# A change to a kernel

A Trainium2 kernel in Tile. Each change is traced through the code before it is run; then its result is given, and at the end why.

## The inputs

From the reference program:

~~~python
D_MODEL = 1024
BATCH = 1
SEQ = 512
DEPTH = 2
N_MIXERS = 4
DN_ALPHA = (2.0 * DEPTH) ** 0.25
DN_BETA = (8.0 * DEPTH) ** -0.25
LN_EPS = 1e-5
GDN_HEADS = 8
GDN_DK = D_MODEL // GDN_HEADS
GDN_DV = D_MODEL // GDN_HEADS
GDN_CONV = 4
GDN_CHUNK = 64
RET_HEADS = 4
RET_DK = D_MODEL // RET_HEADS
RET_DV = 2 * D_MODEL // RET_HEADS
RET_CHUNK = 128
RET_ROPE_BASE = 10000.0
GMLP_CHUNK = 128
GMLP_WIDTH = 2 * D_MODEL
GMLP_GROUPS = 8
SB_HEADS = 16
SB_DH = D_MODEL // SB_HEADS
SB_BLOCK = 128
FFN_HIDDEN = ((8 * D_MODEL // 3 + 255) // 256) * 256
FFN_CONV = 3
F32 = jnp.float32
DEPTH_2 = 1
HG_HEADS = 4
HG_HD = 128
HG_WIDTH = HG_HEADS * HG_HD
HG_CHUNK = 64
NSA_HEADS = 8
NSA_KV_HEADS = 2
NSA_HD = 64
NSA_GROUP = NSA_HEADS // NSA_KV_HEADS
NSA_WIDTH = NSA_HEADS * NSA_HD
NSA_KV_WIDTH = NSA_KV_HEADS * NSA_HD
N_BRANCH = 3
CMP_BLOCK = 32
CMP_STRIDE = 16
CMP_HIDDEN = 256
SLC_BLOCK = 64
SLC_TOPK = 16
SLC_Q_CHUNK = 64
WIN = 512
WIN_Q_BLOCK = 128
ROPE_DIM = NSA_HD // 4
def setup_inputs(seed=0):
    out = dict(first_inputs(seed))
    for name, value in second_inputs(seed + 1).items():
        if name != "x":
            out[name + "_2"] = value
    return out
def setup_inputs(seed=0):
    import zlib
    import numpy as np
    out = dict(_drawn_inputs(seed))
    spreads = {}
    factors = {'cond_b': 8.0,
     'ada_b': 4.429,
     'ffn_conv_b': 8.0,
     'gdn_norm_w': 8.0,
     'norm1_g_2': 6.833,
     'hg_norm_g_2': 22.073,
     'q_norm_g_2': 93.804,
     'k_norm_g_2': 30.593,
     'pe_cmp_2': 200.0,
     'norm2_g_2': 20.198,
     'conv_b_2': 20.775}
    for name, (base, spread) in spreads.items():
        noise = np.random.default_rng([zlib.crc32(name.encode()), seed]).standard_normal(out[name].shape)
        drawn = base * np.exp(spread * noise) if base else spread * noise
        out[name] = __import__('jax').numpy.asarray(drawn.astype(out[name].dtype))
    for name, factor in factors.items():
        out[name] = (out[name] * factor).astype(out[name].dtype)
    return out
~~~

## The kernel

This version passes the check below. Parts that the changes do not touch are left out, as marked.

~~~python
import math
from contextlib import ExitStack
from functools import partial
from itertools import chain, product
import numpy as np
import concourse.bass as bass
import concourse.tile as tile
from concourse import mybir
from concourse._compat import with_exitstack
import concourse._compat as _compat
def _warn_once_fixed(msg, *args, **kwargs):
    kwargs.pop("level", None)
# ... lines 13 to 23 left out
OP = mybir.AluOpType
AX = mybir.AxisListType
PSUM = bass.MemoryType.PSUM
P = 128
T = 512
D = 1024
# ... lines 30 to 105 left out
def kernel_body(ctx: ExitStack, tc: tile.TileContext, a, out: bass.AP):
    nc = tc.nc
    SP = nc.sync
    strict = [False]
# ... lines 110 to 125 left out
    V, A, G, PE = [Engine(e) for e in (nc.vector, nc.scalar, nc.gpsimd, nc.tensor)]
# ... lines 127 to 129 left out
    cpool = ctx.enter_context(tc.tile_pool(name="cpool", bufs=1))
    wpool = ctx.enter_context(tc.tile_pool(name="wpool", bufs=1))
    apool = ctx.enter_context(tc.tile_pool(name="apool", bufs=1))
    tpool = ctx.enter_context(tc.tile_pool(name="tpool", bufs=1))
    psum = ctx.enter_context(tc.tile_pool(name="psum", bufs=1, space=PSUM))
    table = [None, None, [], None, None, None, None, None]
    SETS = {AF.Exp: "natural_log_exp_and_others", AF.Ln: "natural_log_exp_and_others", AF.Silu: "silu_and_others",
            AF.Sin: "silu_and_others"}
    def act(o, i, func, **kw):
        name = SETS.get(func)
        if name is None:
            return A.activation(o, i, func, **kw)
        use_set(name)
        r = A.activation(o, i, func, **kw)
        nosync(r, table[1])
        table[2].append(r)
        return r
# ... lines 147 to 152 left out
    UK = 2
    NA, NZ, NB, NT, NQ, NS = 48, 8, 3, 6, 10, 12
    def at(dt=F32, name="at"):
        return apool.tile([P, T], dt, name=name, tag="a", bufs=NA)
# ... lines 157 to 160 left out
    def tt(name="tt"):
        return tpool.tile([P, T], F32, name=name, tag="t", bufs=NT)
    def qt(name="qt", dt=F32):
        return tpool.tile([P, P], dt, name=name, tag="q", bufs=NQ)
    def sm(name="sm", n=64):
        return tpool.tile([P, 64], F32, name=name, tag="s", bufs=NS)[:, :n]
# ... lines 167 to 178 left out
        t_ = cpool.tile([P, n], F32, name="c_" + name)
# ... lines 180 to 196 left out
    ones = cpool.tile([P, P], F32, name="ones")
# ... lines 198 to 204 left out
        t_ = cpool.tile([P, 1], F32, name=name)
# ... lines 206 to 209 left out
    for half, src in ((0, vec), (1, vecb)):
# ... lines 211 to 219 left out
        raw = wpool.tile([P, UK, 256], F32, name="wr", tag="wr", bufs=4)[:, :nk]
# ... lines 221 to 247 left out
        PE.matmul(ps, w[0], h[0], start=first, stop=False)
        PE.matmul(ps, w[0], h[1], start=False, stop=False)
# ... lines 250 to 257 left out
        for _ in dense_gen(*args, **kw):
            pass
    later = []
    ALL, HALF = slice(0, T), [slice(0, T // 2), slice(T // 2, T)]
    def dense_gen(hs, src, groups, evac, feed=None, split_last=False, late_low=False, mid=None):
# ... lines 263 to 265 left out
        def products(k, cells, ts=ALL, own=False):
# ... lines 267 to 328 left out
    def dense_tm(hs, src, cols, evac, feed=None):
        kt = len(hs) if feed is None else 8
        ps = [psp("mmt") if feed and i in (1, 2) else mmp("mmt") for i in range(4)]
        for k0 in range(0, kt, UK):
# ... lines 333 to 353 left out
    def split(src, pool=None, names=("hh", "hl")):
# ... lines 355 to 357 left out
        table[5] = V.tensor_sub(lo, src, hi)
        return hi, lo
    def affine_split(src, ca, cb, eng=None):
        hi, lo = at(F32R, "hh"), at(F32R, "hl")
        f = tt("hf")
        if eng is A:
            act(f, src, AF.Identity, bias=cb, scale=ca)
        else:
            V.tensor_scalar(f, src, ca, cb, op0=OP.mult, op1=OP.add)
        act(hi, src, AF.Identity, bias=cb, scale=ca)
        table[3] = V.tensor_sub(lo, f, hi)
        return hi, lo
    first = []
    def feed_split(hs, k0, src, ca, cb, half=None, inner=()):
        if k0:
            for j in (k0, k0 + 1):
                hs.append(affine_split(src(j), ca(j), cb(j), A if j % 2 >= 2 else None))
            return
        if half == 0:
            first[:] = [[at(F32R, "hh") for _ in range(2)], [at(F32R, "hl") for _ in range(2)]]
            hs += list(zip(*first))
        ts = HALF[half]
        his, los = [[x[:, ts] for x in f] for f in first]
        f = tt("hf")
        fs = [f[:, t_] for t_ in HALF]
        x0 = src(0, ts)
        table[4] = V.tensor_scalar(his[0], x0, ca(0), cb(0), op0=OP.mult, op1=OP.add)
        for f in inner[:1]:
            f()
        V.tensor_scalar(fs[0], x0, ca(0), cb(0), op0=OP.mult, op1=OP.add)
        V.tensor_sub(los[0], fs[0], his[0])
        x1 = src(1, ts)
        table[7] = act(his[1], x1, AF.Identity, bias=cb(1), scale=ca(1))
        for f in inner[1:]:
            f()
        V.tensor_scalar(fs[1], x1, ca(1), cb(1), op0=OP.mult, op1=OP.add)
        table[3] = V.tensor_sub(los[1], fs[1], his[1])
    def rsqrt_newton(dst, y0, v, eps, tmp):
        V.scalar_tensor_tensor(tmp, y0, -0.5, y0, op0=OP.mult, op1=OP.mult)
        V.scalar_tensor_tensor(tmp, v, eps, tmp, op0=OP.add, op1=OP.mult)
        V.scalar_tensor_tensor(dst, tmp, 1.5, y0, op0=OP.add, op1=OP.mult)
    X = cpool.tile([P, 8, T], F32, name="X")
# ... lines 400 to 403 left out
    def rows_to_cols(ps, nblk, dst, bias, nq=4):
        sb = tt("rowsb")
        act(sb[:, :nblk * P], ps[:, :nblk * P], AF.Copy)
# ... lines 407 to 409 left out
        V.tensor_tensor(dst.rearrange("p (q b) -> p b q", b=nblk),
                        pt[:, :nblk * P].rearrange("p (b r) -> p b r", b=nblk)[:, :, 0:P:P // nq],
                        bias.rearrange("p (q b) -> p b q", b=nblk), op=OP.add)
    pc = psp("pc")
    for k in range(8):
        if k < 3:
            cw = bt(name="cw")
        elif k < 5:
# ... lines 418 to 421 left out
        else:
            cw = [zt(name="cw") for _ in range(2)]
            for hf in range(2):
                SP.dma_start(cw[hf], a["cond_w"][k * P:(k + 1) * P, hf * T:(hf + 1) * T])
        ck = col("c", k).to_broadcast([P, 32])
# ... lines 427 to 433 left out
    def first_loads(b):
        for k in range(8):
            aws[b, k] = at(name="aw")
            SP.dma_start(aws[b, k].rearrange("p (u n) -> p u n", u=2),
                         a["ada_w"][0, k * P:(k + 1) * P, :2 * D].rearrange("p (u n) -> p u n", u=2)[
# ... lines 439 to 448 left out
    def first_x(b):
        for k in (2 * b, 2 * b + 1):
# ... lines 451 to 455 left out
            act(X[:, k], px, AF.Copy)
        if b:
            acc = aws[b, 0]
            nosync(V.tensor_scalar(acc, acc, ecol[:, 0:1], None, op0=OP.mult), table[3])
            for k in range(1, 8):
                V.scalar_tensor_tensor(acc, aws[b, k], ecol[:, k:k + 1], acc, op0=OP.mult, op1=OP.add)
    def first_sum(b):
        pa = psp("pa")
        for k in range(1 if b else 8):
            for u in range(2):
                PE.matmul(pa[64 * u:64 * u + 64, :256],
                          ones[:, :64] if b else ecol[:, k:k + 1].to_broadcast([P, 64]),
# ... lines 468 to 470 left out
        act(aws[b][:, :256], pa[:, :256], AF.Copy)
    def first_rows(b, hs):
# ... lines 473 to 480 left out
        for k in (2 * b, 2 * b + 1):
            hs.append(affine_split(X[:, k], sc1[:, k:k + 1], mod[0][:, k:k + 1]))
    sc1 = sm("sc1", 8)
    jobs, late, done, cnt, pace = [], [], [], [0], [1, None]
    def paced(ins):
        if pace[1] is not None:
# ... lines 487 to 489 left out
    def ada_jobs(w, e, m, bname, vecs):
        for v in vecs:
            for n in (2 * v, 2 * v + 1):
                acc = []
                for k0 in range(0, 8, 2):
                    jobs.append((w, e, m, bname, n, k0, acc))
    def ada_step():
        if jobs:
# ... lines 498 to 500 left out
            late.append((jobs.pop(0), aw))
        if len(late) > 1 or (late and not jobs):
            (w, e, m, bname, n, k0, acc), aw = late.pop(0)
            if k0 == 0:
                acc.append(wpool.tile([P, T], F32, name="adacc", tag="adacc", bufs=2))
# ... lines 506 to 509 left out
            if k0 == 6:
                done.append(acc[0])
                if n % 2:
                    v, ps = n // 2, psp("pad")
                    for j in range(8):
                        PE.matmul(ps[:, j:j + 1], done[j // 4][:, j % 4 * P:j % 4 * P + P], ones[:, :1], start=True,
                                  stop=True)
                    V.tensor_tensor(m[:, v * 8:(v + 1) * 8], ps[:, :8], col(bname, v * 8, 8), op=OP.add)
                    done.clear()
    def tick():
        if quiet[0]:
            return
        cnt[0] += 1
        if cnt[0] % pace[0] == 0:
            ada_step()
    def ada_finish():
        while jobs or late:
            ada_step()
    def out_x():
        for i in range(4):
            for hf in range(2):
                po = psp("po")
                for k in range(4):
                    PE.transpose(po[:, k * P:(k + 1) * P], X[:, hf * 4 + k, i * P:(i + 1) * P], ident)
                ob = tt("ob")
                if hf:
                    V.tensor_copy(ob, po)
                else:
                    act(ob, po, AF.Copy)
                SP.dma_start(out[0, i * P:(i + 1) * P, hf * T:(hf + 1) * T], ob)
    def plus1(dst, src):
        V.tensor_scalar(dst, src, 1.0, None, op0=OP.add)
    def residual_norm(hs, src, gcol, more=None):
        s1, s2, m0 = tt("s1"), tt("s2"), tt("m0")
        st = {}
        def square(j, ts=ALL):
            if ts.start == 0:
                st[j] = s2 if j == 0 else tt("sq")
            act(st[j][:, ts], X[:, j, ts], AF.Square)
            return st[j]
        def shift():
            pm = psp("pm")
            PE.matmul(pm, ones, s1, start=True, stop=True)
            act(m0, pm, AF.Copy, scale=1.0 / 512)
            for i in range(4, 8):
                G.tensor_tensor(X[:, i], X[:, i], m0, op=OP.subtract)
        def squares(i):
            if i == 0:
                V.scalar_tensor_tensor(s1, m0, -4.0, s1, op0=OP.mult, op1=OP.add)
# ... lines 559 to 565 stand in the diff
            for ts in HALF:
                p = st["p", ts.start] = psp("pst").rearrange("p (a t) -> p a t", a=2)
                PE.matmul(p[:, 0], ones, s1[:, ts], start=True, stop=False)
                PE.matmul(p[:, 1], ones, s2[:, ts], start=False, stop=False)
        def evac(j, ps, ts=ALL):
            if ts.start and j == 6:
# ... lines 572 to 577 stand in the diff
            elif j in (2, 3, 4, 5):
                G.tensor_tensor(s1, s1, X[:, j], op=OP.add)
            if j == 3:
                later.append([1, shift])
                for i in range(4):
                    later.append([2 + i, partial(squares, i)])
            if j < 4:
                return
            sq = square(j, ts)
            if j in (4, 5):
                V.tensor_add(s2, s2, sq)
            if j == 5:
                later.append([2, sums])
            if j > 5:
# ... lines 592 to 601 stand in the diff
        def central(half):
            ts = HALF[half]
            if not half:
                for t_, n in ((dl, "dl"), (var, "var"), (y0, "y0")):
                    t_.append(tt(n))
                d2.append(st[7])
                z.append(st[6])
            p = st["p", ts.start]
            act(d2[0][:, ts], p[:, 0], AF.Square, scale=1.0 / D)
            act(dl[0][:, ts], p[:, 0], AF.Copy, scale=1.0 / D)
        def start(half):
            ts = HALF[half]
            p = st["p", ts.start]
            V.scalar_tensor_tensor(var[0][:, ts], p[:, 1], 1.0 / D, d2[0][:, ts], op0=OP.mult, op1=OP.subtract)
            act(y0[0][:, ts], var[0][:, ts], AF.Ln, bias=eps_l)
            if half:
                sub(G, 0, ts)
                sub(G, 1, ts)
        def sub(eng, j, ts):
            eng.tensor_tensor(X[:, j, ts], X[:, j, ts], dl[0][:, ts], op=OP.subtract)
        def estimate(half):
            ts = HALF[half]
            y, t_ = y0[0][:, ts], d2[0][:, ts]
            r = act(y, y, AF.Exp, scale=-0.5)
# ... lines 626 to 638 stand in the diff
            if not more:
                V.scalar_tensor_tensor(X[:, 0, ts], t_, 1.5, z[0][:, ts], op0=OP.add, op1=OP.mult)
        def final(half):
            ts = HALF[half]
            y, t_ = y0[0][:, ts], d2[0][:, ts]
            V.scalar_tensor_tensor(y, t_, 1.5, y, op0=OP.add, op1=OP.mult)
            if not half:
                sub(G, 3, ts)
                return
            for j in (2, 3):
                sub(G, j, ts)
            for j in range(4, 8):
                sub(G, j, ALL)
        dense_fm(hs, src, [[(g * 256, g)] for g in range(4)], evac, split_last=True)
        return (central, start, estimate, improve, final), y0[0], dl[0]
    def gain_cols(l, s):
        g1 = sm("g1", 8)
        V.tensor_scalar(g1, mod[l][:, s * 8:s * 8 + 8], 1.0 / ALPHA, 1.0 / ALPHA, op0=OP.mult, op1=OP.add)
        return g1
    def after_norm(norm, l, which, ml, sc, sh):
        (sums, start, estimate, improve, final), y0, _ = norm
        o = (2 * l + which) * 8
        g, b = col("ln_g", o, 8), col("ln_b", o, 8)
        ca, cb = sm("ca", 8), sm("cb", 8)
        V.scalar_tensor_tensor(ca, mod[ml][:, sc * 8:sc * 8 + 8], 1.0, g, op0=OP.add, op1=OP.mult)
        V.scalar_tensor_tensor(cb, mod[ml][:, sc * 8:sc * 8 + 8], 1.0, b, op0=OP.add, op1=OP.mult)
        V.tensor_add(cb, cb, mod[ml][:, sh * 8:sh * 8 + 8])
        def affine():
            for j in range(8):
                r = G.tensor_scalar(X[:, j], X[:, j], g[:, j:j + 1], b[:, j:j + 1], op0=OP.mult, op1=OP.add)
                nosync(r, table[3])
        def scaled(j, ts=ALL):
            if j == 0:
                improve(ts.start > 0)
                return X[:, j, ts]
            if j == 1:
                final(ts.start > 0)
            r = V.tensor_mul(X[:, j, ts], X[:, j, ts], y0[:, ts])
            if j > 1:
                nosync(r, table[4])
            return X[:, j, ts]
        hs = []
        def feed(k0, half=None):
            if k0 == 0:
                strict[0] = 2
                if half:
                    estimate(1)
            feed_split(hs, k0, scaled, lambda j: ca[:, j:j + 1], lambda j: cb[:, j:j + 1], half,
                       () if half else (partial(sums, 1), partial(start, 1)))
            strict[0] = False
# ... lines 689 to 691 left out
    def conv(ps, dst, taps, bias=None):
        K = len(taps)
        if bias is None:
            act(dst, ps, AF.Identity, scale=taps[K - 1])
        else:
            act(dst, ps, AF.Identity, scale=taps[K - 1], bias=bias)
# ... lines 698 to 700 left out
    def ffn(l, hs, feed, more=None, aside=None):
        gate = {}
        hid, hidb = {}, {}
        def ev(tag, ps):
# ... lines 705 to 711 left out
            def u1():
# ... lines 713 to 718 left out
                hid[j] = split(gate[j], (at, lambda *_: hl), ("uh", "ul"))
# ... lines 720 to 726 left out
        g2 = gain_cols(l, 5)
        return residual_norm([hid[j] for j in range(22)], a["ffn_down"][l], g2, more)
    def gdn(hs, feed, mid):
# ... lines 730 to 739 left out
        def ev(tag, ps):
# ... lines 741 to 744 left out
            st = {}
            def s0():
                st["a"] = tt("gacc")
                conv(ps, st["a"], taps((8, 0, 16)[kind] + h))
            def s1():
                acc = d = st["a"]
# ... lines 751 to 754 left out
                st["pt"] = transposed(d)
            def s2():
                pt = st["pt"]
# ... lines 758 to 767 left out
        dense_fm(hs, w, [[(1024, 0), (1280, 1), (1536, 2)], [(1792, 3)]], ev, feed, mid=mid)
        pab = mmp("pab")
        for k0 in range(0, 8, 4):
            abw = wpool.tile([P, UK, 256], F32, name="wr", tag="wr", bufs=4).rearrange(
                "p a b -> p (a b)").rearrange("p (k n) -> p k n", k=4)
# ... lines 773 to 782 left out
        act(par[:16, 2:3], par[:16, 1:2], AF.Exp)
        V.tensor_scalar(par[:16, 2:3], par[:16, 2:3], -1.0, None, op0=OP.mult)
        u, e1, sp = tt("abu"), tt("abe"), tt("abs")
        act(u[:16], pab[:16], AF.Identity, bias=par[:16, 0:1], scale=misc[:16, 0:1])
        V.scalar_tensor_tensor(e1[:16], u[:16], -1.0, u[:16], op0=OP.mult, op1=OP.min)
        act(e1[:16], e1[:16], AF.Exp)
        act(e1[:16], e1[:16], AF.Ln, bias=1.0)
# ... lines 790 to 804 left out
        act(beta, lb, AF.Exp)
        act(egc, gc, AF.Exp)
# ... lines 807 to 809 left out
        act(eglast, glast, AF.Exp)
        rr = cpool.tile([P, 64], F32, name="rr")
        rk, rq = rr[:, :32], rr[:, 32:]
        def l2norm(o):
            ln = sm("lnr", 32)
            act(ln, ssq[:, o:o + 32], AF.Ln, bias=eps_r)
            V.tensor_scalar(ln, ln, -0.5, None, op0=OP.mult)
            y0, tm = sm("y0", 32), sm("tm", 32)
            act(y0, ln, AF.Exp)
            rsqrt_newton(rr[:, o:o + 32], y0, ssq[:, o:o + 32], eps_r, tm)
# ... lines 820 to 823 left out
        act(brg, row1, AF.Exp)
        V.tensor_scalar(brg, brg, -1.0, None, op0=OP.mult)
        V.tensor_sub(kdec, glast, gc)
        act(kdec, kdec, AF.Exp)
        V.tensor_mul(kdec, kdec, rk)
        rc = qt("rc")
        for i, v in enumerate((row1, gc)):
# ... lines 831 to 840 left out
        def decayed(h, lhs, rhs, roff, dst):
# ... lines 842 to 848 left out
            for c in range(4):
                cs = slice(c * P, c * P + P)
                PE.matmul(pk[:, cs], lhs[:, cs], rhs[:, cs], start=True, stop=True)
            for c in range(4):
                j = h * 4 + c
                cs = slice(c * P, c * P + P)
# ... lines 855 to 891 left out
        def four(f, lhs, rhs):
            pq = psp("pq")
            for c in range(4):
                cs = slice(c * P, c * P + P)
# ... lines 896 to 927 left out
        S = [Sg[:, h * P:(h + 1) * P] for h in range(8)]
# ... lines 929 to 932 left out
        def gated_norm(c):
            cs = slice(c * P, c * P + P)
            ro, tm = sm("ro", 8), sm("rtm", 8)
# ... lines 936 to 955 left out
            def gated(h):
                def f():
# ... lines 958 to 960 left out
                    if c == 3:
                        res.append(split(zT[h]))
# ... lines 963 to 966 left out
        def step(c, h):
            cs, j, h0 = slice(c * P, c * P + P), h * 4 + c, h // 4 * 4
            d = {}
            def s0():
                if h == h0 and c < 3:
                    pk = psp("pkt")
                    for u in range(h0, h0 + 4):
                        PE.transpose(pk[:, (u - h0) * P:(u - h0 + 1) * P], kT[u][:, cs], ident)
                    kts[c, h0] = tt("kt")
                    act(kts[c, h0], pk, AF.Copy)
# ... lines 977 to 982 left out
                p1, p2 = mmp("sc1"), psp("sc2")
                d["p"] = [p1[:, :P], p1[:, P:2 * P], p1[:, 2 * P:3 * P], p2[:, :P], p2[:, P:2 * P]]
                if c == 0:
                    d["rp"] = vt[h][:, cs]
                else:
                    ro_ = kts["r", h0]
                    PE.matmul(d["p"][0], kT[h][:, cs], S[h], start=True, stop=True)
                    PE.matmul(d["p"][3], qT[h][:, cs], S[h], start=True, stop=True)
                    d["rp"], d["oi"] = ro_[:, 0, h - h0], ro_[:, 1, h - h0]
                    V.scalar_tensor_tensor(d["rp"], d["p"][0], brg[:, j:j + 1], vt[h][:, cs], op0=OP.mult, op1=OP.add)
                    act(d["oi"], d["p"][3], AF.Copy, scale=egc[:, j:j + 1])
            def s1():
                PE.matmul(d["p"][1], VT[h][:, cs], d["rp"], start=True, stop=True)
# ... lines 996 to 999 left out
                act(d["vn"], d["p"][1], AF.Copy)
            def s2():
                if c < 3:
                    PE.matmul(d["p"][2], kts[c, h0][:, (h - h0) * P:(h - h0 + 1) * P], d["vs"], start=True, stop=True)
                    if c == 0:
                        V.tensor_copy(S[h], d["p"][2])
                    else:
                        V.scalar_tensor_tensor(S[h], S[h], eglast[:, j:j + 1], d["p"][2], op0=OP.mult, op1=OP.add)
                PE.matmul(d["p"][4], Aq[h][:, cs], d["vn"], start=True, stop=True)
                if c == 0:
                    act(O[c, h], d["p"][4], AF.Copy)
# ... lines 1011 to 1016 left out
        strict[0] = True
        norms = []
        for t in range(len(steps) + 2):
# ... lines 1020 to 1026 left out
            if t >= 9 and (t - 9) % 8 == 0:
                norms.append(gated_norm((t - 9) // 8))
# ... lines 1029 to 1032 left out
        strict[0] = False
        return res
    def retention(hs, feed):
# ... lines 1036 to 1039 left out
        gam = [bt(name="gam") for _ in range(2)]
# ... lines 1041 to 1043 left out
        R, held = {}, {}
        def ev_qk(j, ps):
# ... lines 1046 to 1048 left out
            p1, p2 = held.pop(j - 1), held.pop(j)
            d1, d2 = at(name="rq1"), at(name="rq2")
            m2, m4 = tt("m2"), tt("m4")
            V.tensor_mul(d1, p1, rot[:, 0])
            V.tensor_mul(m2, p2, rot[:, 1])
            G.tensor_tensor(d1, d1, m2, op=OP.subtract)
            V.tensor_mul(d2, p1, rot[:, 1])
            V.tensor_mul(m4, p2, rot[:, 0])
            G.tensor_tensor(d2, d2, m4, op=OP.add)
# ... lines 1058 to 1063 left out
        for h in range(4):
            tiles = [at(name="AT") for _ in range(2)]
# ... lines 1066 to 1076 left out
        def ev_v(cc):
            def f(i, ps):
                h, hf = cc // 2, cc % 2
                if hf == 0:
                    vv[i, h] = at(name="rv")
                act(vv[i, h][:, hf * 256:hf * 256 + 256], ps, AF.Copy)
# ... lines 1083 to 1092 left out
        for h in range(4):
            o = []
            st, mv, rsd, tm = sm("bst", 24), sm("bmv", 8), sm("brs", 4), sm("btm", 4)
            for i in range(4):
# ... lines 1097 to 1099 left out
                V.bn_stats(st[:, 6 * i:6 * i + 6], po)
                V.bn_aggr(mv[:, 2 * i:2 * i + 2], st[:, 6 * i:6 * i + 6])
                oi = tt("ro")
                act(oi, po, AF.Copy)
                o.append(oi)
            act(rsd, mv[:, 1:8:2], AF.Ln, bias=eps_r)
            act(rsd, rsd, AF.Exp, scale=-0.5)
            rsqrt_newton(rsd, rsd, mv[:, 1:8:2], eps_r, tm)
            for i in range(4):
                V.tensor_scalar(o[i], o[i], mv[:, 2 * i:2 * i + 1], rsd[:, i:i + 1], op0=OP.subtract, op1=OP.mult)
            for d in range(4):
# ... lines 1111 to 1114 left out
                V.tensor_mul(g, g, pt)
                res.append(split(g))
        return res
    def rms_split(gname, sc, sh, pr):
        ca = sm("ca", 8)
        V.scalar_tensor_tensor(ca, mod[2][:, sc * 8:sc * 8 + 8], 1.0, col(gname, 0, 8), op0=OP.add, op1=OP.mult)
        var, y0, tm = tt("var"), tt("y0"), tt("tm")
        hs = []
        def row(j, ts=ALL):
            t_ = tt("xr")
            r = V.tensor_mul(t_[:, ts], X[:, j, ts], y0[:, ts])
            if j > 1:
                nosync(r, table[4])
            return t_[:, ts]
        def feed(k0, half=None):
            if k0 == 0:
                ts = HALF[half]
                act(var[:, ts], pr[half], AF.Copy, scale=1.0 / D)
                act(y0[:, ts], pr[half], AF.Ln, bias=eps_r, scale=1.0 / D)
                table[6] = act(y0[:, ts], y0[:, ts], AF.Exp, scale=-0.5)
                rsqrt_newton(y0[:, ts], y0[:, ts], var[:, ts], eps_r, tm[:, ts])
            feed_split(hs, k0, row, lambda j: ca[:, j:j + 1], lambda j: mod[2][:, sh * 8 + j:sh * 8 + j + 1], half)
        return hs, feed
    def norm_norm():
        g, b = col("ln_g", 24, 8), col("ln_b", 24, 8)
        cs_ = qt("nncols")[:, :64].rearrange("p (a b) -> p a b", a=8)
        g2, gb, b2, ca, gca, bca = [cs_[:, i] for i in range(6)]
        tot, sc_ = cs_[:, 6], cs_[:, 7]
        V.tensor_mul(g2, g, g)
        V.tensor_mul(gb, g, b)
        V.tensor_mul(b2, b, b)
        for i, x in enumerate((g2, gb, b2)):
            V.tensor_reduce(tot[:, i:i + 1], x, axis=AX.X, op=OP.add)
        pc_ = psp("pnn")
        PE.matmul(pc_[:, :3], ones, tot[:, :3], start=True, stop=True)
        V.tensor_scalar(sc_[:, 0:1], pc_[:, 0:1], -1.0 / D, None, op0=OP.mult)
        V.tensor_scalar(sc_[:, 1:2], pc_[:, 1:2], -2.0 / D, None, op0=OP.mult)
        V.tensor_scalar(sc_[:, 3:4], pc_[:, 2:3], 1.0 / D, 1e-6, op0=OP.mult, op1=OP.add)
        V.tensor_scalar(b2, g2, 2.0, sc_[:, 0:1], op0=OP.mult, op1=OP.add)
        V.tensor_scalar(gb, gb, 2.0, sc_[:, 1:2], op0=OP.mult, op1=OP.add)
        S = [at(name="nn%d" % i) for i in range(3)]
        p = []
        def more(j, sq, ts=ALL):
            if j == 4:
                ada_finish()
# ... lines 1160 to 1166 stand in the diff
                    V.scalar_tensor_tensor(S[i][:, ts], x[:, ts], w[:, j:j + 1], S[i][:, ts], op0=OP.mult, op1=OP.add)
            if j == 7:
# ... lines 1169 to 1217 stand in the diff
        def evac(j, ps, ts=ALL):
            V.scalar_tensor_tensor(X[:, j, ts], ps[:, ts], mod[2][:, gi * 8 + j:gi * 8 + j + 1], X[:, j, ts],
                                   op0=OP.mult, op1=OP.add)
            if squares is None:
                return
            if ts.start == 0:
                sqs[j] = s2 if j == 0 else tt("sq")
            sq = sqs[j]
            act(sq[:, ts], X[:, j, ts], AF.Square)
            if 0 < j < 6:
                V.tensor_add(s2, s2, sq)
            if j == 5:
                def sums():
                    for t_ in HALF:
                        squares.append(psp("prms")[:, t_])
                        PE.matmul(squares[-1], ones, s2[:, t_], start=True, stop=False)
                later.append([1, sums])
            if j > 5:
                PE.matmul(squares[ts.start > 0], ones, sq[:, ts], start=False, stop=j == 7)
        return dense_gen(hs, src, [[(g * 256, g)] for g in range(4)], evac, split_last=squares is not None)
    def residual2(*args):
        for _ in residual_gen(*args):
            pass
    def ffn2(hs, feed):
        gate, hid, hidb = {}, {}, {}
        def taps(j):
            return [col("conv_w_2", t_ * 44 + j) for t_ in range(3)], col("conv_b_2", j)
        def ev(tag, ps):
            j = tag % 64
            acc = tt("facc")
            def g1():
                gate[j] = acc
                act(acc, acc, AF.Silu)
            def u2():
                if 8 <= j < 14:
                    if j % 2 == 0:
                        hidb[0] = bt(F32R, "ulb")
                    hl = hidb[0][:, j % 2]
                else:
                    hl = (zt if j >= 14 else at)(F32R, "ul")
                hid[j] = split(gate[j], (at, lambda *_: hl), ("uh", "ul"))
            if tag < 64:
                return [lambda: conv(ps, acc, *taps(j)), g1]
            return [lambda: conv(ps, acc, *taps(22 + j)),
                    lambda: G.tensor_tensor(gate[j], gate[j], acc, op=OP.mult), u2]
# ... lines 1263 to 1267 left out
    def rope_tables():
# ... lines 1269 to 1274 left out
        V.tensor_tensor(ang, posf.unsqueeze(2).to_broadcast([P, 4, 8]), inv.unsqueeze(1).to_broadcast([P, 4, 8]),
# ... lines 1276 to 1278 left out
        V.tensor_scalar(rn, rn, magic, None, op0=OP.subtract)
# ... lines 1280 to 1285 left out
        V.tensor_scalar(rn, rc, math.pi, None, op0=OP.is_gt)
# ... lines 1287 to 1294 left out
        paced(SP.dma_start(gq, a["q_norm_g_2"].to_broadcast([P, 64])))
        paced(SP.dma_start(gk, a["k_norm_g_2"].rearrange("o b d -> o (b d)").to_broadcast([P, 192])))
        V.tensor_scalar(gq, gq, 0.125, None, op0=OP.mult)
        return rs, rc, gq, gk
    def gate_bounds():
# ... lines 1300 to 1302 left out
        paced(V.tensor_tensor(ltm, l0, l1, op=OP.max))
        V.tensor_sub(lb, l0, ltm)
        V.tensor_sub(olb, l1, ltm)
        act(lb, lb, AF.Exp)
        act(olb, olb, AF.Exp)
# ... lines 1308 to 1311 left out
        act(lnolb, olb, AF.Ln)
        return lb, olb, lnolb
    def mixer2(hs, feed):
# ... lines 1315 to 1319 left out
        def ev_h(tag, ps):
            kind, h = tag // 8, tag % 8
            if kind == 0:
                z, e = tt("hz"), tt("he")
                hk[h], hb[h] = at(name="hk"), at(name="hb")
                def s0():
                    act(z, ps, AF.Copy)
                    V.scalar_tensor_tensor(e, z, -1.0, z, op0=OP.mult, op1=OP.min)
                    act(e, e, AF.Exp)
                def s1():
                    act(e, e, AF.Ln, bias=1.0)
                    V.scalar_tensor_tensor(e, z, 0.0, e, op0=OP.min, op1=OP.subtract)
                    V.tensor_sub(hk[h], e, z)
                def s2():
                    act(hk[h], hk[h], AF.Exp, bias=lnolb[:, h:h + 1])
                    act(e, e, AF.Exp)
                def s3():
                    act(e, e, AF.Ln, bias=lb[:, h:h + 1], scale=olb[:, h:h + 1])
                    V.tensor_tensor_scan(hb[h], keep, e, 0.0, op0=OP.mult, op1=OP.add)
                return [s0, s1, s2, s3]
            elif kind == 1:
# ... lines 1341 to 1349 left out
        def ev_kv(br):
            def f(i, ps):
# ... lines 1352 to 1355 left out
                act(K[i][:, br * P:(br + 1) * P], ps[:, :P], AF.Copy)
                if br == 0:
                    act(K[i][:, 384:], ps[:, P:], AF.Copy)
                else:
                    act(VV[i][:, br - 1, :, 0:64], ps[:, P:].rearrange("p (g d) -> p g d", g=2), AF.Copy)
                if br == 2:
                    sq = tt("nsq")
                    G.tensor_tensor(sq[:, :384], K[i][:, :384], K[i][:, :384], op=OP.mult)
                    V.tensor_reduce(ssk[:, i * 6:i * 6 + 6], sq[:, :384].rearrange("p (n d) -> p n d", d=64),
                                    axis=AX.X, op=OP.add)
            return f
        def ev_q(hf):
            def f(i, ps):
                if hf == 0:
                    Q[i] = at(name="nQ")
                act(Q[i][:, hf * 256:(hf + 1) * 256], ps, AF.Copy)
                if hf == 1:
                    sq = tt("nsq")
                    G.tensor_tensor(sq, Q[i], Q[i], op=OP.mult)
                    V.tensor_reduce(ssq_[:, i * 8:i * 8 + 8], sq.rearrange("p (n d) -> p n d", d=64),
                                    axis=AX.X, op=OP.add)
            return f
        def nsa_norm(ss, r_):
            n = ss.shape[1]
            V.tensor_scalar(ss, ss, 1.0 / 64, None, op0=OP.mult)
            act(r_, ss, AF.Ln, bias=eps_r)
            act(r_, r_, AF.Exp, scale=-0.5)
            rsqrt_newton(r_, r_, ss, eps_r, sm("ntm", n))
        def rope(x3, n, i):
            cb = rc[:, i, :].unsqueeze(1).to_broadcast([P, n, 8])
            sb = rs[:, i, :].unsqueeze(1).to_broadcast([P, n, 8])
# ... lines 1387 to 1396 left out
        for hf in range(2):
            dense_tm(hs, w, [2048 + hf * 256], [ev_q(hf)])
        pg = mmp("png")
        for k0 in range(0, 8, 4):
            gw = wpool.tile([P, UK, 256], F32, name="wr", tag="wr", bufs=4).rearrange(
                "p a b -> p (a b)").rearrange("p (k n) -> p k n", k=4)
# ... lines 1403 to 1409 left out
        act(gz[:32], pg[:32], AF.Copy)
        dense_fm(hs, w, [[(512, 0), (768, 1)]], ev_h)
        V.scalar_tensor_tensor(ge[:32], gz[:32], -1.0, gz[:32], op0=OP.mult, op1=OP.min)
        act(ge[:32], ge[:32], AF.Exp)
        act(ge[:32], ge[:32], AF.Ln, bias=1.0)
        V.scalar_tensor_tensor(ge[:32], gz[:32], 0.0, ge[:32], op0=OP.min, op1=OP.subtract)
        act(ge[:32], ge[:32], AF.Exp)
# ... lines 1417 to 1498 left out
        for hf in range(2):
# ... lines 1500 to 1503 left out
        def compress():
            nonlocal kc
            for kv in range(2):
                for g in range(2):
                    y = yts[kv][:, g * 256:(g + 1) * 256]
                    for half in range(2):
                        o = xk[kv][half][:, :, g * 32:g * 32 + 31]
                        yy = y[:, half * 8:half * 8 + 248].rearrange("p (n l) -> p l n", l=8)
# ... lines 1512 to 1516 left out
            for k0 in range(0, 16, 2):
                raw = []
                for kv in range(2):
                    raw.append(wpool.tile([P, UK, 256], F32, name="wr", tag="wr", bufs=4))
# ... lines 1521 to 1535 left out
            for kv in range(2):
                w2.append(wpool.tile([P, UK, 256], F32, name="wr", tag="wr", bufs=4)[:, :, :128].rearrange(
# ... lines 1538 to 1558 left out
        def hgrn_head(h):
# ... lines 1560 to 1564 left out
            def job(l):
# ... lines 1566 to 1568 left out
                def s0():
                    x = d[l] = tt("hx")
                    b2 = b.rearrange("p (n w) -> p n w", w=2 * m)
# ... lines 1572 to 1582 left out
                def s3():
                    pl = d["p", l] = mmp("hpl")
                    for c in range(4):
                        cs = slice(c * P, c * P + P)
# ... lines 1587 to 1592 left out
            def state():
# ... lines 1594 to 1606 left out
                def s3():
                    pt = mmp("hpt")
                    for c in range(3):
                        cs = slice(c * P, c * P + P)
                        PE.transpose(pt[:, cs], d["ke"][:, cs], ident)
                    act(d["ke"][:, :384], pt[:, :384], AF.Copy)
                def s4():
                    pS = mmp("hpS")
                    for c in range(3):
                        cs = slice(c * P, c * P + P)
                        PE.matmul(pS[:, cs], d["ke"][:, cs], hv[c][:, h * P:(h + 1) * P], start=True, stop=True)
                    S = d["S"] = at(name="hS")
                    V.tensor_copy(S[:, :P], pS[:, :P])
                    for c in (1, 2):
                        cs = slice(c * P, c * P + P)
# ... lines 1622 to 1624 left out
            def out():
                ss, r_, tm = sm("hss", 4), sm("hr", 4), sm("htm", 4)
                def o0():
                    d["po"] = mmp("hpo")
                    for c in range(4):
                        cs = slice(c * P, c * P + P)
# ... lines 1631 to 1636 left out
                def o1():
                    for c in range(4):
                        cs = slice(c * P, c * P + P)
# ... lines 1640 to 1647 left out
                def o5():
                    for c in range(4):
                        cs = slice(c * P, c * P + P)
# ... lines 1651 to 1686 left out
        st = {}
# ... lines 1688 to 1824 left out
        strict[0] = STRICT
        for n_, _ in enumerate(compress()):
            next(hd, None)
        side = chain(hd, residual_gen(lambda: [hout[h] for h in range(4)], a["w_out_2"][0], 2))
        for _ in attention(score):
            next(side, None)
        for _ in side:
            pass
        strict[0] = False
        return nout
    hs = []
# ... lines 1836 to 1850 left out
    hs = gdn(hs, feed, mid)
    y0 = residual_norm(hs, a["gdn_w_out"], gain_cols(0, 2))
    ada_finish()
    hf = after_norm(y0, 0, 0, 0, 4, 3)
# ... lines 1855 to 1857 left out
    y0 = ffn(0, *hf)
    ada_finish()
    hf = after_norm(y0, 0, 1, 1, 1, 0)
    ada_jobs(a["ada_w"][1], ecol, mod[1], "ada_b1", range(2, 6))
    ada_jobs(a["w_ada_2"][0], e2col, mod[2], "b_ada_2", range(6))
    hs = retention(*hf)
    y0 = residual_norm(hs, a["ret_w_out"], gain_cols(1, 2))
    hf = after_norm(y0, 1, 0, 1, 4, 3)
    more, finish = norm_norm()
    pace[0] = 2
    tables = []
    ys = ffn(1, *hf, more, lambda: tables.extend(rope_tables()))
    hs = mixer2(*finish(*ys))
# ... lines 1871 to 1877 left out
def build(inputs):
# ... lines 1879 to 1882 left out
    parts = []
# ... lines 1884 to 1902 left out
~~~

## The check

Each version is built for the chip and then run in the instruction-level simulator with its race detector on. The run must end, and the outputs must be finite and agree with the reference within bounds. A version can fail by a data race, a semaphore race, a deadlock, NaN or inf, wrong values, a read of memory that it has not written, or a refusal by the build. The simulator fills memory that was never written with NaN and refuses most reads of bytes that still belong to an earlier tile. Tile gives a tile its slot at its first write; tiles of one tag take their slots in the order in which the code first writes them, while other ready work may be reordered; a deadlock over slots is found when the kernel is built.

## Change 1, to the kernel above

~~~diff
--- before.py
+++ after.py
@@ -559,7 +559,7 @@
             paced(V.tensor_sub(X[:, i], X[:, i], m0))
             sq = square(i)
             if more:
-                more(i, sq)
+                more[0](i, sq)
             if i:
                 V.tensor_add(s2, s2, sq)
         def sums():
@@ -572,6 +572,8 @@
                 strict[0] = 2
                 central(0)
                 start(0)
+                if more:
+                    more[1](0, dl[0])
             V.scalar_tensor_tensor(X[:, j, ts], ps[:, ts], gcol[:, j:j + 1], X[:, j, ts], op0=OP.mult, op1=OP.add)
             if j == 1:
                 G.tensor_tensor(s1, X[:, 0], X[:, 1], op=OP.add)
@@ -592,10 +594,13 @@
                 p = st["p", ts.start]
                 PE.matmul(p[:, 0], ones, X[:, j, ts], start=False, stop=False)
                 PE.matmul(p[:, 1], ones, sq[:, ts], start=False, stop=j == 7)
-            if more:
-                more(j, sq, ts)
             if ts.start and j == 6:
                 estimate(0)
+            elif ts.start and more:
+                more[2](0, y0[0])
+                more[0](6, st[6], ts)
+            if more and not (ts.start and j == 6):
+                more[0](j, sq, ts)
             if ts.start and j == 7:
                 strict[0] = False
         d2, dl, var, y0, z = [], [], [], [], []
@@ -626,13 +631,15 @@
             if not half:
                 table[6] = r
             if not half:
-                sub(V, 0, ts)
-                sub(V, 1, ts)
+                sub(G if more else V, 0, ts)
+                sub(G if more else V, 1, ts)
                 sub(G, 2, ts)
             if not more:
                 G.tensor_tensor(z[0][:, ts], X[:, 0, ts], y, op=OP.mult)
             V.scalar_tensor_tensor(t_, y, -0.5, y, op0=OP.mult, op1=OP.mult)
             V.scalar_tensor_tensor(t_, var[0][:, ts], eps_l, t_, op0=OP.add, op1=OP.mult)
+            if more:
+                final(half)
         def improve(half):
             ts = HALF[half]
             y, t_ = y0[0][:, ts], d2[0][:, ts]
@@ -1160,7 +1167,10 @@
                 V.scalar_tensor_tensor(ca, mod[2][:, 8:16], 1.0, col("norm1_g_2", 0, 8), op0=OP.add, op1=OP.mult)
                 V.tensor_mul(gca, ca, g)
                 V.tensor_mul(bca, ca, b)
-            for i, (x, w) in enumerate(((sq, g2), (X[:, j], b2), (X[:, j], gb))):
+            xw = ((sq, g2), (X[:, j], b2), (X[:, j], gb))
+            for i, (x, w) in enumerate(xw):
+                if j == 7 and ts.start:
+                    continue
                 if j == 0:
                     V.tensor_scalar(S[i], x, w[:, :1], None, op0=OP.mult)
                 else:
@@ -1169,49 +1179,70 @@
                 if ts.start == 0:
                     p.extend([mmp("pn") for _ in range(3)])
                 for i in range(3):
-                    PE.matmul(p[i][:, ts], ones, S[i][:, ts], start=True, stop=True)
+                    if ts.start:
+                        x, w = xw[i]
+                        PE.matmul(p[i][:, ts], w[:, j:j + 1].to_broadcast([P, P]), x[:, ts], start=True, stop=False)
+                for i in range(3):
+                    PE.matmul(p[i][:, ts], ones, S[i][:, ts], start=not ts.start, stop=True)
+        def parts(half, *xs):
+            return [x[:, HALF[half]] for x in xs]
+        def rms_u(half, dl):
+            u, dl_, p0, p1 = parts(half, S[0], dl, *p[:2])
+            V.tensor_mul(u, p1, dl_)
+            V.tensor_sub(u, p0, u)
+        def rms_v(half, y0):
+            if not half:
+                ys[:] = [at(name="y1"), at(name="yy")]
+            u, v, y0_, y1_, p2 = parts(half, S[0], S[1], y0, ys[0], p[2])
+            V.tensor_mul(v, u, y0_)
+            V.tensor_add(v, v, p2)
+            V.scalar_tensor_tensor(v, v, 1.0 / D, y0_, op0=OP.mult, op1=OP.mult)
+            act(y1_, v, AF.Ln, bias=sc_[:, 3:4])
+            act(y1_, y1_, AF.Exp, scale=-0.5)
+        ys = []
         def finish(stats, y0, dl):
-            sums, start, estimate, _, final = stats
-            y1, yy = at(name="y1"), at(name="yy")
+            central, start, estimate, _, final = stats
+            y1, yy = ys
             hs = []
-            def rms(ts):
-                u, v, tm, y0_, y1_ = [x[:, ts] for x in (S[0], S[1], S[2], y0, y1)]
-                V.tensor_mul(u, p[1][:, ts], dl[:, ts])
-                V.tensor_sub(u, p[0][:, ts], u)
-                V.tensor_mul(v, u, y0_)
-                V.tensor_add(v, v, p[2][:, ts])
-                V.scalar_tensor_tensor(v, v, 1.0 / D, y0_, op0=OP.mult, op1=OP.mult)
-                act(y1_, v, AF.Ln, bias=sc_[:, 3:4])
-                act(y1_, y1_, AF.Exp, scale=-0.5)
+            def rms_end(half):
+                v, tm, y0_, y1_, yy_ = parts(half, S[1], S[2], y0, y1, yy)
                 rsqrt_newton(y1_, y1_, v, sc_[:, 3:4], tm)
-                V.tensor_mul(yy[:, ts], y0_, y1_)
-            def row(j, f, ts):
-                c = tt("nc")[:, ts]
+                V.tensor_mul(yy_, y0_, y1_)
+            def row(j, f, c, ts):
                 act(c, y1[:, ts], AF.Identity, bias=mod[2][:, j:j + 1], scale=bca[:, j:j + 1])
                 V.tensor_mul(f, X[:, j, ts], yy[:, ts])
                 V.scalar_tensor_tensor(f, f, gca[:, j:j + 1], c, op0=OP.mult, op1=OP.add)
             def feed(k0, half=None):
                 ts = ALL if half is None else HALF[half]
                 if k0 == 0:
+                    strict[0] = 2
                     if half:
-                        sums(1)
-                        start(1)
                         estimate(1)
-                    final(half)
-                    rms(ts)
-                for j in (k0, k0 + 1):
+                        rms_v(1, y0)
+                    rms_end(half)
+                if half is None:
+                    fs, cs = [[tt(n) for _ in range(2)] for n in ("hf", "nc")]
+                else:
+                    fs, cs = [parts(0, t_) + parts(1, t_) for t_ in (tt("hf"), tt("nc"))]
+                for j, f, c in zip((k0, k0 + 1), fs, cs):
                     if not half:
                         hs.append((at(F32R, "hh"), at(F32R, "hl")))
-                    f = tt("hf")[:, ts]
-                    row(j, f, ts)
+                    row(j, f, c, ts)
                     table[7] = act(hs[j][0][:, ts], f, AF.Copy)
+                if half == 0:
+                    central(1)
+                    start(1)
+                for j, f in zip((k0, k0 + 1), fs):
                     table[4] = table[5] = V.tensor_sub(hs[j][1][:, ts], f, hs[j][0][:, ts])
+                if half == 0:
+                    rms_u(1, dl)
+                strict[0] = False
                 if k0 == 6:
                     for j in range(8):
                         nosync(G.tensor_tensor(X[:, j], X[:, j], y0, op=OP.mult), table[5])
                         G.tensor_scalar(X[:, j], X[:, j], g[:, j:j + 1], b[:, j:j + 1], op0=OP.mult, op1=OP.add)
             return hs, feed
-        return more, finish
+        return (more, rms_u, rms_v), finish
     def residual_gen(hs, src, gi, squares=None):
         s2 = tt("s2") if squares is not None else None
         sqs = {}
~~~

### Trace

**Step 1. Inventory, in diff order.**
- `squares`: `more(i, sq)` becomes `more[0](i, sq)`.
- `evac`, j=6 second half: adds `more[1](0, dl[0])`, which is `rms_u`. It touches S[0], PSUM p[0] and p[1], and dl.
- `evac` tail: for j=6 second half, `more` is postponed to j=7, after `more[2](0, y0[0])` (`rms_v`: S[0], S[1], p[2], y0, y1).
- `estimate`: the subtractions of X rows 0 and 1 move from V to G when `more` is set; `final(half)` is appended.
- `more`: the j=7 second-half V products are skipped. PE forms them from a broadcast w column, then accumulates `ones` × S.
- `finish`: `rms` is split into `rms_u`, `rms_v` and `rms_end`; y1 and yy (tag "a") are allocated in `rms_v(0)`; `central(1)`, `start(1)` and `rms_u(1)` run in `feed(0, 0)`; the hf/nc tiles (tag "t") are arranged differently.
- The return value becomes a tuple.

**Step 2. Names and calls.** `more` is now the tuple `(more, rms_u, rms_v)`. The printed call sites use `more[0]`, `more[1]`, `more[2]` or truth tests. `estimate` calls `final`, defined later in the same function, but `dense_fm` runs after every definition. `ys` inside `norm_norm` is bound before any callback runs, and `rms_v(0)` fills it before `finish` unpacks it. The `ys` that `ffn(1, ...)` returns into is another variable.

**Step 3. Order of the split evacuations.** `central(0)` at j=6 second half reads statistics whose last matmul comes at j=7 first half, so the order is 6a, 7a, 6b, 7b.
- 6a: `more[0](6, sq, 0:256)`.
- 7a: S first halves updated, three `pn` tiles taken, `ones` × S with `start=not ts.start` = True, stop=True.
- 6b: `central(0)`, `start(0)`, `rms_u(0)`; after X and its square, `estimate(0)` with `final(0)`.
- 7b: `rms_v(0)`, `more(6, b)`, `more(7, b)`.

Does `rms_u(0)` read p before it is written? p[0] and p[1], columns 0:256, were completed at 7a. It overwrites S[0][:, 0:256], whose last reader is the 7a matmul, a WAR that Tile tracks.

**Step 4. Is y0 final when `rms_v(0)` reads it?** `estimate(0)` at 6b writes t_, then `final(0)` executes `V.scalar_tensor_tensor(y, t_, 1.5, y, ...)`. 7b follows, and the Newton step occurs once per half. `feed` no longer calls `final`, and `estimate(1)` supplies it for half 1.

**Step 5. Does the postponed `more(6, b)` still see its inputs?** It needs X[:, 6, 256:512] and st[6][:, 256:512]. `final(0)` subtracts only row 3, half 0; rows 4 to 7 are subtracted in `final(1)`, in `feed(0, 1)`. st[6] is also `z[0]`, but the printed writes to z are under `if not more`. st[7] becomes d2, whose first half is overwritten at 6b after its 7a readers. Its second half is squared at 7b, read by PE twice, and overwritten by `central(1)` only in `feed(0, 0)`. Both inputs are intact.

**Step 6. The new PSUM accumulation.** At 7b, for i=0,1,2: `PE.matmul(p[i][:, ts], w[:, j:j+1].to_broadcast([P, P]), x[:, ts], start=True, stop=False)`. The result on every partition m is the sum over k of w[k,7]·x[k,t], exactly the term V used to add to S before `ones` reduced it. The second loop adds `ones` × S holding j=0..6, start=False.

start=True clears the has_written bits of the whole 2 KiB bank, as the Trainium skill's PSUM page states, but not the data. Columns 0:256 are finished and get no further accumulation, so that clear is harmless. The three groups are separate [P, 512] fp32 tiles, one bank each. Operands are fp32 SBUF; N is 256; the broadcast stationary form already occurs as `ecol[...].to_broadcast([P, 64])`.

**Step 7. Bank conflict?** V reads p[0] and p[1] first halves at 6b and p[2] at 7b, before the 7b matmuls in code. Tile serialises two engines in one bank of a tensor, so PE cannot write columns 256:512 during those reads. Each new V instruction takes one PSUM tensor: `tensor_mul(u, p1, dl_)`, `tensor_sub(u, p0, u)`, `tensor_add(v, v, p2)`.

**Step 8. Half 1 in `feed`.** `feed(0, 0)` runs `rms_end(0)`: S[1] first half still holds v, because `more(6, b)` writes only 256:512; S[2] is scratch and its first half was consumed at 7a. y1 was written by `rms_v(0)`, and yy is first written here before `row` reads it. Then `central(1)` writes dl second half, `start(1)` writes var and y0, and `rms_u(1)` reads dl. `feed(0, 1)` runs `estimate(1)`, `rms_v(1)`, `rms_end(1)`. `rms_v(1)` does not reallocate ys because of `if not half`. X rows 0 and 1 are subtracted in half 1 by `start(1)` on G, before `row` reads them.

**Step 9. hf/nc shapes.** `parts(0, t_) + parts(1, t_)` gives two 256-wide views; j=0 uses the first, j=1 the second, matching `y1[:, ts]` of 256. For half None there are two full tiles of each. The f written by `row` stays until the later `V.tensor_sub`, with no overlap between the two j.

**Step 10. Slots of tag "t" (6).** At 6b: st6, st7, dl, var, y0 = 5; s1 and s2 end with the sums matmuls. In `feed(0, 0)`, st6 is dead after the 7b readers, so dl, var, y0, st7, nc, hf = 6. That is exactly full. `feed(0, 1)` needs two more, but the half-0 pair's last access, `tensor_sub`, is earlier in code and waits on nothing later. From k0=2: y0 plus two hf and two nc = 5; dl ends with the G subtractions of `final(1)`. k0=4 likewise reuses pairs whose users precede it. No cycle appears.

**Step 11. Tag "a".** y1 is now first written at 7b, while hid tiles may occupy many slots. Their readers are the ffn_down matmuls. Row 7's second-half PSUM is complete by 7b, so those readers stand earlier in code and do not depend on y1. The wait ends. yy is first written in `feed`.

**Step 12. Strict mode and hints.** The bodies of `strict`, `nosync` and most of `dense_gen` are left out. The printed `nosync` edges point to instructions recorded earlier. `table[6]` is still set in `estimate(0)`, `table[7]` at each hi copy, and `table[4]`/`table[5]` at each sub. Strict code order agrees with the data order above.

**Step 13. Weighing.** No printed line yields a fault. The riskiest new access is the split accumulation at 7b, closed by start=True then start=False on the same columns of private banks, with S at j=6 updated just before. Next is the six-slot count in `feed(0, 0)`, closed by st6's last readers preceding it. The remaining risk lies in the omitted ordering helpers. The forecast is a pass.

Verdict before the run: it passes the check (chance of passing: 84 in 100).

### Result

The version passed the check.

## Why change 1 passed

A near version deadlocked:

~~~text
DeadlockException: Deadlock detected!
Tile wr_14790 (needed by I-14791, InstDMACopy from kernel.py::221) is waiting for a slot of tag 'wr' (without tag= or offset=, a tile's tag is its name) of pool 'wpool' (bufs=4); all of that tag's slots are held by wr_14618, wr_14624, wr_14696, wr_14702.
Tile hf_14491 (needed by I-14494, InstTensorTensor from kernel.py::116) is waiting for a slot of tag 't' of pool 'tpool' (bufs=6); all of that tag's slots are held by dl_14416, hf_14483, nc_14492, sq_14391, var_14417, y0_14418.
If the tiles on a line above must be live at the same time, raise bufs= for their tag or give some of them another tag.
  line 1930, in kernel: nc, arrays = build(inputs)
[cut]
~~~

From that version to this one:

~~~diff
--- before.py
+++ after.py
@@ -1209,6 +1209,5 @@
                 rsqrt_newton(y1_, y1_, v, sc_[:, 3:4], tm)
                 V.tensor_mul(yy_, y0_, y1_)
-            def row(j, f, ts):
-                c = tt("nc")[:, ts]
+            def row(j, f, c, ts):
                 act(c, y1[:, ts], AF.Identity, bias=mod[2][:, j:j + 1], scale=bca[:, j:j + 1])
                 V.tensor_mul(f, X[:, j, ts], yy[:, ts])
@@ -1222,11 +1221,13 @@
                         rms_v(1, y0)
                     rms_end(half)
-                fs = []
-                for j in (k0, k0 + 1):
+                if half is None:
+                    fs, cs = [[tt(n) for _ in range(2)] for n in ("hf", "nc")]
+                else:
+                    fs, cs = [parts(0, t_) + parts(1, t_) for t_ in (tt("hf"), tt("nc"))]
+                for j, f, c in zip((k0, k0 + 1), fs, cs):
                     if not half:
                         hs.append((at(F32R, "hh"), at(F32R, "hl")))
-                    fs.append(tt("hf")[:, ts])
-                    row(j, fs[-1], ts)
-                    table[7] = act(hs[j][0][:, ts], fs[-1], AF.Copy)
+                    row(j, f, c, ts)
+                    table[7] = act(hs[j][0][:, ts], f, AF.Copy)
                 if half == 0:
                     central(1)
~~~

The tightest place is tag `t` in `feed(0, 0)`, with six slots. While the first pair of rows is formed, `dl`, `var`, `y0` and the j=7 square (which became `d2`) must stay live, because `central(1)`, `start(1)` and the later `estimate(1)` still use them. That leaves two slots.

The near version took a full tile for each `hf` and each `nc`, although each half uses only 256 columns. Row 0's `hf` is kept until `V.tensor_sub(hs[j][1][:, ts], f, hs[j][0][:, ts])`, which comes after both rows and after `central(1)` and `start(1)`. Row 1 needs its own `hf` and `nc`, so seven tiles are wanted. The message shows this: `dl_14416`, `var_14417`, `y0_14418`, `sq_14391`, `hf_14483` and `nc_14492` hold all six while `hf_14491` waits. The subtraction that would free `hf_14483` stands behind that wait in the code, and strict mode (`strict[0] = 2` in `feed`) keeps that order here. The `wr` line is likely the weight stream backed up behind it.

This version packs both rows' halves into one tile each: `[parts(0, t_) + parts(1, t_) for t_ in (tt("hf"), tt("nc"))]`. Four plus two is six. The views are disjoint, and `zip((k0, k0 + 1), fs, cs)` gives each row its own. The slot rule comes from the message and the code's `NT` of 6.

The trace in hindsight. The forecast was right. Step 10 decided it: "dl, var, y0, st7, nc, hf = 6. That is exactly full." A recount gives the same six, and the near message confirms that only one `sq` tile is still held there, so the j=6 square has been released. Step 9 supplies the reason the `hf` and `nc` tiles take two slots and not the three live at once in the near version (row 0's `hf`, row 1's `hf` and `nc`): the 256-wide views.



Steps 3 and 11 rest on the left-out part of `dense_gen`, step 6 on the left-out `mmp` for one bank per tile, and step 12 on the left-out `strict` and `nosync` helpers. The pass settles these doubts for the simulated build and run: no slot cycle, no race, and values within bounds for the 7b accumulation. It settles nothing about a run on the chip, which is not run.

To carry over. When a change delays the last reader of a temporary past later allocations of the same tag, count the tiles live at that point against `bufs`. Check too whether half-width temporaries share one tile or take a slot each.
